# A change to a kernel

A Trainium2 kernel in raw Bass. Each change is traced through the code before it is run; then its result is given, and at the end why.

## The inputs

From the reference program:

~~~python
D_MODEL = 2048
BATCH = 1
SEQ = 256
DEPTH = 1
CHUNK = 64
EPS = 1e-6
M_HEADS = 4
M_DV = 256
M_DQK = 128
M_WIDTH = M_HEADS * M_DV
M_QK_WIDTH = M_HEADS * M_DQK
C_WIDTH = 1024
C_GROUPS = 8
C_KERNEL = 3
D_FF = 5504
F_KERNEL = 3
SPLIT_SIZES = (M_QK_WIDTH, M_QK_WIDTH, M_WIDTH, M_WIDTH, M_HEADS, M_HEADS,
               C_WIDTH, C_WIDTH, C_WIDTH, D_MODEL, D_MODEL)
IN_WIDTH = sum(SPLIT_SIZES)
F_GATE_OFFSET = 2 * M_QK_WIDTH + 2 * M_WIDTH + M_HEADS
DEPTH_2 = 2
N_MIXERS = 2
NORM_EPS = 1e-6
GLA_HEADS = 4
GLA_QK = D_MODEL // 2
GLA_V = D_MODEL
GLA_DK = GLA_QK // GLA_HEADS
GLA_DV = GLA_V // GLA_HEADS
GLA_GATE_RANK = 16
GLA_GATE_TAU = 16.0
GLA_CHUNK = 64
GLA_IN = 2 * GLA_QK + 2 * GLA_V + GLA_GATE_RANK
MLA_HEADS = 16
MLA_Q_RANK = 512
MLA_KV_RANK = 512
MLA_NOPE = 128
MLA_ROPE = 64
MLA_V = 128
MLA_WIDTH = MLA_HEADS * MLA_V
MLA_IN = MLA_Q_RANK + MLA_KV_RANK + MLA_ROPE + MLA_WIDTH
ROPE_THETA = 10000.0
Q_BLOCK = 128
_drawn_inputs = setup_inputs
def setup_inputs(seed=0):
    out = dict(first_inputs(seed))
    for name, value in second_inputs(seed + 1).items():
        if name != "x":
            out[name + "_2"] = value
    return out
def setup_inputs(seed=0):
    import zlib
    import numpy as np
    out = dict(_drawn_inputs(seed))
    spreads = {}
    factors = {'mlstm_head_g': 4.639, 'norm_ffn_g': 2.7, 'ffn_conv_b': 2.699}
    for name, (base, spread) in spreads.items():
        noise = np.random.default_rng([zlib.crc32(name.encode()), seed]).standard_normal(out[name].shape)
        drawn = base * np.exp(spread * noise) if base else spread * noise
        out[name] = __import__('jax').numpy.asarray(drawn.astype(out[name].dtype))
    for name, factor in factors.items():
        out[name] = (out[name] * factor).astype(out[name].dtype)
    return out
~~~

## The kernel

This version passes the check below. Parts that the changes do not touch are left out, as marked.

~~~python
from contextlib import ExitStack
import concourse.bass as bass
from concourse import mybir
P = 128
T = 256
D = 2048
KT = D // P
CHUNK = 64
PI = 3.14159265358979
PI_INSIDE = 3.1415925
EPS = 1e-6
M_HEADS, M_DV, M_DQK = 4, 256, 128
C_TILES = 1024 // P
D_FF = 5504
F_TILES = D_FF // P
# ... lines 16 to 19 left out
UNIT = 1024
RING = 4
# ... lines 22 to 47 left out
def program(nc, x_in, stream_in, params_in, v_bias_in, gk2_in, positions_in, out):
# ... lines 49 to 56 left out
    def count(which, name, i, j):
        start, per = base[name]
        k = start[which] + j
        return k if i is None else i * per[which] + k
# ... lines 61 to 68 left out
    with ctx:
        def sb(name, shape, dt=fp32):
            return ctx.enter_context(nc.sbuf_tensor(name, shape, dt))
        def sem(name):
            return ctx.enter_context(nc.semaphore(name))
# ... lines 74 to 78 left out
        raw = sb("raw", [P, RING, UNIT])
        w_hi = sb("w_hi", [P, RING, UNIT], fp32r)
        w_lo = sb("w_lo", [P, RING, UNIT], fp32r)
        apart = sb("apart", [P, LINE // 4 * 3 // 4])
        n_hi = sb("n_hi", [P, KT, T], fp32r)
        n_lo = sb("n_lo", [P, KT, T], fp32r)
# ... lines 85 to 92 left out
        rstd = sb("rstd", [P, T])
        g_both = sb("g_both", [P, KT])
        ones = sb("ones", [P, P])
        ident = sb("ident", [P, P])
# ... lines 97 to 100 left out
        rcol = sb("rcol", [P, 2])
        eps_eps_col = sb("eps_eps_col", [P, 1])
        std_c = sb("std_c", [P, 8])
        root_c = sb("root_c", [P, 8])
# ... lines 105 to 111 left out
            def place(self, name, shape, dt=fp32):
                n = 4
                for s in shape[1:]:
                    n *= s
                t = nc.alloc_sbuf_tensor_at(name, shape, dt, offset=self.at)
                self.at += -(-n // 32) * 32
                assert self.at <= arena_end, (name, self.at - arena_end)
                return t
# ... lines 120 to 124 left out
        sig_m = a.place("sig_m", [P, T])
        sig_c = a.place("sig_c", [P, T])
# ... lines 127 to 132 stand in the diff
        a = Arena(mixer_temps)
        decay = a.place("decay", [P, 3, P])
# ... lines 135 to 138 left out
        v_bias = a.place("v_bias", [P, M_HEADS, M_DV])
        qT = a.place("qT", [P, T])
        kT = a.place("kT", [P, T])
        vm = a.place("vm", [P, 2, M_DV])
# ... lines 143 to 173 left out
        squares_all = Arena(arena_start).place("squares_all", [P, KT, T])
# ... lines 175 to 253 left out
        diag = a.place("diag", [P, 4, P])
# ... lines 255 to 267 left out
        turns = Arena(sumsq_at).place("turns", [P, T])
        a = Arena(normed_at)
# ... lines 270 to 277 stand in the diff
                if n == name:
                    return par[:, at:at + k]
# ... lines 280 to 288 left out
        def fours(columns):
            return columns.rearrange("p (g m) -> p g m", m=4)
# ... lines 291 to 293 left out
        tok = [pb("tok0"), pb("tok1")]
        att = [pb(f"att{i}") for i in range(4)]
# ... lines 296 to 308 stand in the diff
        cz_ready = sem("cz_ready")
        branch_ready = sem("branch_ready")
# ... lines 311 to 313 left out
        xlo_ready = sem("xlo_ready")
# ... lines 315 to 321 left out
        raw_ready = [sem("raw_ready0"), sem("raw_ready1")]
        hi_ready = sem("hi_ready")
        lo_ready = sem("lo_ready")
        unit_done = sem("unit_done")
# ... lines 326 to 330 left out
        stat_ready = sem("stat_ready")
        std_ready = sem("std_ready")
        rstd_ready = sem("rstd_ready")
# ... lines 334 to 336 left out
        sums_ready = sem("sums_ready")
        cstd_ready = sem("cstd_ready")
        eps_ready = sem("eps_ready")
        diag_ready = sem("diag_ready")
        root_ready = sem("root_ready")
# ... lines 342 to 354 left out
        dve_step = sem("dve_step")
# ... lines 356 to 432 left out
        apv_ready = sem("apv_ready")
        aout_ready = used_sem("aout_ready")
# ... lines 435 to 441 stand in the diff
            return w[:, s, :].rearrange("p (k c) -> p k c", c=P)[:, :, NARROW:P]
        def is_pad(name, i, j):
            return j == 16 + PAD and (name == "latent" or name == "mla" and isinstance(i, int))
        def taken(eng, b, name, i, j):
            eng.wait_ge(acc_taken[b], FREE + count(1 + b, name, i, j + 1))
# ... lines 447 to 450 left out
        class Chain:
# ... lines 452 to 466 left out
            def wait(self):
                self.eng.wait_ge(self.steps, self.n if self.i is None else self.i * self.per + self.n)
# ... lines 469 to 481 stand in the diff
        LATE = 6
        @block.sync
        def _(sp):
            def load_x(g):
                sp.dma_start(x[:, 4 * g:4 * g + 4, :], x_in[:, 4 * g:4 * g + 4, :]).then_inc(x_loaded[g], 16)
            load_x(0)
# ... lines 488 to 499 stand in the diff
            sp.wait_ge(lo_ready, 4)
            sp.dma_start(raw[:, 2:4, :], stream_in[3].rearrange("p (u n) -> p u n", u=2)).then_inc(raw_ready[1], 16)
            def load(n, slot, source):
                sp.wait_ge(lo_ready, 2 * n - 2)
                sp.dma_start(raw[:, 2 * slot:2 * slot + 2, :],
                             stream_in[source].rearrange("p (u n) -> p u n", u=2)).then_inc(raw_ready[slot], 16)
            def load_halves(n, slot, source, half):
                sp.wait_ge(lo_ready, 2 * n - 2)
                sp.dma_start(raw[:, 2 * slot:2 * slot + 2, :],
                             stream_in[source, :, half * UNIT:(half + 1) * UNIT].rearrange("u p n -> p u n"))\
                    .then_inc(raw_ready[slot], 16)
# ... lines 511 to 516 left out
            for c, (pair, half) in enumerate(((0, 0), (1, 0), (2, 0), (0, 1), (1, 1), (2, 1))):
                load_halves(latent_at + c, c % 2, slice(latent_at + 2 * pair, latent_at + 2 * pair + 2), half)
                if c == 3:
                    sp.wait_ge(unit_done, LATENT)
                    for n in range(KEY_CHUNKS):
                        sp.dma_start(key_raw[:, n, :, :].rearrange("p k c -> p (k c)"),
                                     stream_in[latent_at + 8 + n]).then_inc(key_loaded, 16)
# ... lines 524 to 535 left out
            for g in range(KT // 4):
                for half, added in enumerate((x_added_pool, x_added)):
                    tiles = slice(4 * g + 2 * half, 4 * g + 2 * half + 2)
                    sp.wait_ge(added, FREE + g + 1)
                    sp.dma_start(out[:, tiles, :], x[:, tiles, :]).then_inc(stored, 16)
            sp.wait_ge(stored, 16 * (KT // 2))
        @block.tensor
        def _(pe):
            def unit(name, i, j):
                u, s, _ = unit_of(name, i, j)
                pe.wait_ge(lo_ready, u + 1)
                return s
            def bank(b, name, i, j):
                uses = count(1 + b, name, i, j)
                if i is not None or uses:
                    pe.wait_ge(acc_taken[b], FREE + uses)
                return acc[b]
            def tile(out, s, c, hi, lo, k, first, last):
                wc = slice(c * P, (c + 1) * P)
                nc.tensor.matmul(out, w_hi[:, s, wc], hi[:, k, :], start=first, stop=False)
                nc.tensor.matmul(out, w_hi[:, s, wc], lo[:, k, :], start=False, stop=False)
                return nc.tensor.matmul(out, w_lo[:, s, wc], hi[:, k, :], start=False, stop=last)
            def feature_tile(name, i, j, b, use, hi, lo, ready=(), unscaled=None, between=None, within=None):
                o = bank(b, name, i, use)[:, 0:T]
                for n in range(2):
                    s = unit(name, i, j + n)
                    for c in range(8):
                        if unscaled is not None:
                            pe.wait_ge(xlo_ready, UNSCALED[unscaled] * KT + 8 * n + c + 1)
                        if c % 4 == 0:
                            for signal, per in ready:
                                pe.wait_ge(signal, FREE + (8 * n + c + 4) // per)
                        if 8 * n + c == 12 and within is not None:
                            within()
                        last = tile(o, s, c, hi, lo, 8 * n + c, n + c == 0, 8 * n + c == KT - 1)
                    last.then_inc(unit_done, 1)
                    if n == 0 and between is not None:
                        between()
            def token_tiles(name, i, j, units, per_unit, width, hi, lo, k0=0, between=None):
# ... lines 575 to 578 left out
                for n in range(units):
# ... lines 580 to 592 left out
                    last.then_inc(unit_done, 1)
            def split_sum(hi, lo):
                nc.tensor.matmul(att[3][:, 0:T], ones_r[:, :], hi[:, :], start=True, stop=False)
                return nc.tensor.matmul(att[3][:, 0:T], ones_r[:, :], lo[:, :], start=False, stop=True)
            def norm_sum_ffn():
                pe.wait_ge(fsumlo_ready, 1)
                split_sum(fsum_hi, fsum_lo).then_inc(stat_ready, 1)
            def cleared(o):
                nc.tensor.matmul(o, zeros_r[:, :], ones_r[:, 0:2], start=True, stop=False)
            def column_sum(at, source, only=True, last=True):
                for t in range(2):
                    ins = nc.tensor.matmul(att[3][:, at + t:at + t + 1], source[:, t * P:(t + 1) * P],
                                           ones[:, 0:1], start=only, stop=last and (only or t == 1))
                return ins
            def norm_sum(n):
                before = POOLED[n] * KT
                if SUMS[n]:
                    pe.wait_ge(cstd_ready, SUMS[n])
                cleared(att[3][:, 0:2])
                pe.wait_ge(sq_added, FREE + before + KT - 1)
                column_sum(0, sumsq, only=False, last=False)
                pe.wait_ge(sq_ready, before + KT)
                column_sum(0, square[:, 1, :], only=False).then_inc(sums_ready, 1)
# ... lines 616 to 622 stand in the diff
            def narrow_tile(o, s, k):
                both = w_hi[:, s, k % 8 * P:(k % 8 + 1) * P]
                nc.tensor.matmul(o, both, n_hi[:, k, :], start=k == 0, stop=False)
# ... lines 626 to 652 stand in the diff
                for t in range(2):
                    nc.tensor.matmul(att[2][:, t:t + 1], a_row[:, t * P:(t + 1) * P],
                                     ident[0:M_HEADS, bass.ds(i, 1)], start=True, stop=True)
                nc.tensor.matmul(att[1][:, :], ones[0:M_HEADS, :], mm_own[:, i, :], start=True, stop=True)\
                    .then_inc(bcast_ready, 1)
            def decay_scores(i):
                pe.wait_ge(qk_ready, 2 * i + 2)
                nc.tensor.matmul(att[0][:, 0:T], kT[:, 0:P], qT[:, :], start=True, stop=True)
                nc.tensor.matmul(att[0][:, T:T + P], kT[:, P:T], qT[:, P:T], start=True, stop=True)\
                    .then_inc(scores_ready, 1)
            def weighted_values(i):
# ... lines 664 to 666 left out
                pe.wait_ge(tok_taken, FREE + count(3, "mix", i, 1) * 2)
                for v in range(2):
                    o = att[1][:, v * T:(v + 1) * T]
                    vv = slice(v * P, (v + 1) * P)
                    nc.tensor.matmul(o, vm[:, 0, vv], early, start=True, stop=False)
                    nc.tensor.matmul(o[:, P:T], vm[:, 1, vv], late, start=False, stop=True)
                nc.tensor.matmul(att[2][:, 0:T], ones[:, :], early, start=True, stop=False)
                nc.tensor.matmul(att[2][:, P:T], ones[:, :], late, start=False, stop=True)\
                    .then_inc(pv_ready, 1)
            def head_sum(i):
# ... lines 677 to 689 stand in the diff
            decay_scores(0)
            feature_tile("mix", 0, 12, 1, 2, n_hi, n_lo)
            feature_tile("mix", 0, 14, 0, 2, n_hi, n_lo)
            weighted_values(0)
            feature_tile("mix", 0, 16, 1, 3, n_hi, n_lo)
            feature_tile("mix", 0, 18, 0, 3, n_hi, n_lo)
            feature_tile("mix", 0, 20, 1, 4, n_hi, n_lo)
            head_sum(0)
            feature_tile("mix", 0, 22, 0, 4, n_hi, n_lo)
            with pe.Fori(1, M_HEADS) as i:
                feature_tile("mix", i, 0, 1, 0, n_hi, n_lo)
                feature_tile("mix", i, 2, 0, 0, n_hi, n_lo)
                decays(i)
                token_tiles("mix", i, 4, 4, 4, M_DV, n_hi, n_lo)
                decay_scores(i)
                feature_tile("mix", i, 8, 1, 1, n_hi, n_lo)
                weighted_values(i)
                feature_tile("mix", i, 10, 0, 1, n_hi, n_lo)
                feature_tile("mix", i, 12, 1, 2, n_hi, n_lo)
                feature_tile("mix", i, 14, 0, 2, n_hi, n_lo)
                head_sum(i)
                feature_tile("mix", i, 16, 1, 3, n_hi, n_lo)
                feature_tile("mix", i, 18, 0, 3, n_hi, n_lo)
                feature_tile("mix", i, 20, 1, 4, n_hi, n_lo)
                feature_tile("mix", i, 22, 0, 4, n_hi, n_lo)
            with pe.Fori(0, KT // 2) as i:
                for m in range(2):
                    feature_tile("merge", i, 6 * m, 1, 2 * m, n_hi, n_lo)
                    feature_tile("merge", i, 6 * m + 2, 0, 2 * m, n_hi, n_lo)
                    for n, (hi, lo) in enumerate(((hm_hi, hm_lo), (yc_hi, yc_lo))):
# ... lines 720 to 727 left out
                        last.then_inc(unit_done, 1)
# ... lines 729 to 739 left out
            with pe.Fori(0, KT // 2) as i:
                for m in range(2):
                    o = bank(1 - m, "wdown", i, 0)[:, 0:T]
                    for n in range(6):
# ... lines 744 to 747 left out
                        last.then_inc(unit_done, 1)
            def norm_sums_out():
# ... lines 750 to 752 left out
                nc.tensor.matmul(att[3][:, T:2 * T], eps_tile[:, :], sumsq[:, :], start=False, stop=True)\
                    .then_inc(stat_ready, 1)
            o = bank(1, "rank", None, 0)[:, 0:T]
            for n in range(2):
                s = unit("rank", None, n)
                for k in range(8 * n, 8 * n + 8):
                    pe.wait_ge(xlo_ready, UNSCALED["pre0"] * KT + k + 1)
# ... lines 760 to 839 left out
            part_tile(first_out, unit("glaout", 0, 0), range(0, 8), og_hi, og_lo, first=True).then_inc(unit_done, 1)
# ... lines 841 to 845 left out
            part_tile(first_out, late_slot, range(12, 16), og_hi, og_lo, last=True).then_inc(unit_done, 2)
            part_tile(second_out, unit("glaout", 0, 3), range(8, 16), og_hi, og_lo, last=True).then_inc(unit_done, 1)
# ... lines 848 to 852 left out
            def low_ready(k):
                pe.wait_ge(xlo_ready, UNSCALED["pre1"] * KT + k + 1)
# ... lines 855 to 867 left out
            pe.wait_ge(tok_taken, FREE + 2 * count(3, "latent", None, 0))
# ... lines 869 to 878 left out
            for n in range(4):
# ... lines 880 to 882 left out
                last.then_inc(unit_done, 1)
            for n in range(2):
                s = unit("latent", None, 4 + n)
                part_tile(keys[n], s, range(8), n_hi, n_lo, first=True).then_inc(unit_done, 1)
# ... lines 887 to 891 left out
            for pair in ((0, 1), (2, 3)):
                slots = [(6 + n) % RING for n in pair]
                for k in range(12, KT):
                    low_ready(k)
                    for n, s in zip(pair, slots):
                        last = tile(queries[n], s, k - 8, n_hi, n_lo, k, False, k == KT - 1)
                        if k == KT - 1:
                            last.then_inc(unit_done, 1)
            key_out = att[2][:, T:2 * T]
            pe.wait_ge(keylo_ready, 2)
            for k in range(KT):
                nc.tensor.matmul(key_out, key_w[:, k, :], n_hi[:, k, :], start=k == 0, stop=False)
# ... lines 904 to 916 stand in the diff
                pe.wait_ge(lsq_ready, 2 * A_TILES)
                column_sum(6, l_square[:, 2 * A_TILES - 1, :], only=False).then_inc(sums_ready, 1)
            for n in range(2):
                s = unit("latent", None, 10 + n)
                part_tile(keys[n], s, range(8, KT), n_hi, n_lo, last=True).then_inc(unit_done, 1)
# ... lines 922 to 964 left out
            def mla(i):
# ... lines 966 to 968 left out
                last.then_inc(unit_done, 2)
                if first:
                    key_sums()
                pair_tile(i, 2, 1, 0, 0, between=key_root if first else None).then_inc(unit_done, 1)
                pair_tile(i, 3, 0, 1, 0).then_inc(unit_done, 1)
                pair_tile(i, 4, 1, 1, A_TILES).then_inc(unit_done, 1)
                pair_tile(i, 5, 0, 2, A_TILES).then_inc(unit_done, 1)
# ... lines 976 to 984 left out
                pe.wait_ge(tok_taken, FREE + 2 * count(3, "mla", i, 1))
# ... lines 986 to 1005 left out
        def _(act):
# ... lines 1007 to 1010 left out
            def high(u, s, use, pad=False):
                if s % 2 == 0:
                    act.wait_ge(raw_ready[s // 2], 16 * use + 16)
                if not isinstance(u, int) or u >= RING:
                    act.wait_ge(unit_done, u - RING + 1)
                if isinstance(u, int) and u in NARROW_UNITS:
                    nc.scalar.activation(low_columns(w_hi, s), low_columns(raw, s), ACT.Copy).then_inc(hi_ready, 1)
                elif pad:
                    nc.scalar.activation(w_hi[:, s, 0:P], raw[:, s, 0:P], ACT.Copy).then_inc(hi_ready, 1)
                else:
                    nc.scalar.activation(w_hi[:, s, :], raw[:, s, :], ACT.Copy).then_inc(hi_ready, 1)
            def unit_is_done(name, i, j):
                act.wait_ge(unit_done, unit_of(name, i, j)[0] + 1)
# ... lines 1024 to 1029 left out
            def norm_std(n, total=att[3][:, 0:T], bias=eps_col[:, :]):
                act.wait_ge(stat_ready, STAT[n] + 1)
                nc.scalar.activation(std[:, :], total, ACT.Sqrt, bias=bias, scale=1.0 / D)\
                    .then_inc(std_ready, 1)
            def column_root(at, columns, scale, bias):
                return nc.scalar.activation(std_c[:, at:at + columns], att[3][:, at:at + columns], ACT.Sqrt,
                                            bias=bias, scale=scale)
            act.dma_start(par[:, :], params_in).then_inc(loaded, 16)
            eps = eps_col[:, :]
# ... lines 1039 to 1047 left out
            def first_squares(g):
                nc.scalar.activation(squares_all[:, 4 * g:4 * g + 4, :], x[:, 4 * g:4 * g + 4, :],
                                     ACT.Square).then_inc(squares_ready, 1)
            for k in range(KT):
                if k == 2:
                    act.wait_ge(first_loaded, 16)
                    nc.scalar.activation(low_columns(w_hi, 0), low_columns(raw, 0), ACT.Copy).then_inc(hi_ready, 1)
# ... lines 1055 to 1068 stand in the diff
                                     bias=pcols("b_gate")[0:32, :]).then_inc(row_pre, 1)
                chain.link(nc.scalar.activation(f_row[32:64, :], f_row[32:64, :], ACT.Identity,
                                                bias=pcols("b_gate")[32:64, :]))
                chain.link(nc.scalar.activation(f_abs[32:64, :], f_row[32:64, :], ACT.Abs))
            def gate_logs_of_rows():
                chain.link(nc.scalar.activation(f_exp[32:64, :], f_abs[32:64, :], ACT.Exp, scale=-1.0))
                nc.scalar.activation(f_log[32:64, :], f_exp[32:64, :], ACT.Ln, bias=1.0).then_inc(row_log, 1)
            def mix(i):
                first = isinstance(i, int)
                late = LATE if first else 0
                for j in range(24):
                    if j == (12 if first else 5):
                        act.wait_ge(h_ready, FREE + i)
                        act.wait_ge(bcast_ready, i + 1)
                        nc.scalar.activation(a_col[:, :], att[2][:, 0:2], ACT.Copy).then_inc(a_col_ready, 1)
# ... lines 1084 to 1097 left out
                    if j == 16 + late:
                        act.wait_ge(hstat_ready, i + 1)
                        nc.scalar.activation(h_std[:, :], att[3][:, 0:T], ACT.Sqrt, bias=eps,
                                             scale=1.0 / M_DV).then_inc(hstd_ready, 1)
                    if j == (23 if first else 18):
                        act.wait_ge(hm_ready, FREE + 2 * i + 2)
                        nc.scalar.activation(hm_hi[:, bass.ds(2 * i, 2), :], hm[:, :, :], ACT.Copy)\
                            .then_inc(hmhi_ready, 1)
                    if j in (19, 23):
                        n = (j - 19) // 4
                        act.wait_ge(cz_ready, 2 * i + n + 1)
# ... lines 1109 to 1123 stand in the diff
                        gate_logs_of_rows()
                    if j == (7 if first else 1):
                        taken(act, 1, "mix", i, 0)
                        nc.scalar.activation(qT[:, :], qT[:, :], ACT.Identity,
# ... lines 1128 to 1191 left out
            def up_high(i):
                act.wait_ge(fact_ready, FREE + i + 1)
                nc.scalar.activation(f_hi[:, i, :], f_act[:, :], ACT.Copy).then_inc(fhi_ready, 1)
# ... lines 1195 to 1399 left out
            def mla(i):
                first = isinstance(i, int)
                for j in range(16):
# ... lines 1403 to 1409 left out
                    if j == 0:
# ... lines 1411 to 1414 left out
                        if first:
                            act.wait_ge(sums_ready, SUMS["latent_kv"] + 1)
                            column_root(6, 1, 1.0 / A_RANK, e_c[:, 0:1])
                            column_root(7, 1, 1.0 / A_RANK, e_c[:, 1:2]).then_inc(cstd_ready, 1)
                    if j == 7:
                        unit_is_done("mla", i, j)
                        for t in range(2):
                            nc.scalar.activation(va[:, t, :], tok[t][:, :], ACT.Copy).then_inc(tok_taken, 1)
# ... lines 1423 to 1450 left out
        def _(dve):
# ... lines 1452 to 1455 left out
            def rest(u, s, pad=False):
                dve.wait_ge(hi_ready, u + 1)
                if isinstance(u, int) and u in NARROW_UNITS:
                    nc.vector.tensor_tensor(high_columns(w_hi, s), low_columns(raw, s),
                                            low_columns(w_hi, s).bitcast(fp32), ALU.subtract).then_inc(lo_ready, 1)
                elif pad:
                    nc.vector.tensor_tensor(w_lo[:, s, 0:P], raw[:, s, 0:P], w_hi[:, s, 0:P].bitcast(fp32),
                                            ALU.subtract).then_inc(lo_ready, 1)
                else:
                    nc.vector.tensor_tensor(w_lo[:, s, :], raw[:, s, :], w_hi[:, s, :].bitcast(fp32),
                                            ALU.subtract).then_inc(lo_ready, 1)
            def unit_is_done(name, i, j):
                dve.wait_ge(unit_done, unit_of(name, i, j)[0] + 1)
            def norm_rstd(n):
                dve.wait_ge(std_ready, NORM[n] + 1)
                nc.vector.reciprocal(rstd[:, :], std[:, :]).then_inc(rstd_ready, 1)
                dve.wait_ge(rstd_ready, NORM[n] + 1)
            dve.wait_ge(loaded, 16)
            def first_low(k):
                dve.wait_ge(xhi_ready, k + 1)
                nc.vector.scalar_tensor_tensor(
                    out=n_lo[:, k, :], in0=x[:, k, :], scalar=pcols("g_mix")[:, k:k + 1],
                    in1=n_hi[:, k, :].bitcast(fp32), op0=ALU.mult, op1=ALU.subtract).then_inc(xlo_ready, 1)
            def squares_step(n, ready, wide, at):
                dve.wait_ge(squares_ready, ready)
                if n:
                    dve.wait_ge(msum_added, n)
                nc.vector.tensor_tensor(squares_all[:, 0:wide, :], squares_all[:, 0:wide, :],
                                        squares_all[:, at:at + wide, :], ALU.add).then_inc(msum_added, 1)
            for k in range(KT):
                if k == 2:
# ... lines 1487 to 1494 stand in the diff
            split("gates", None, 1)
            nc.vector.tensor_tensor(g_both[:, :], pcols("g_out"), pcols("g_pre0"), ALU.mult)\
# ... lines 1497 to 1499 left out
            def gate_rows():
                dve.wait_ge(gatelow_ready, 1)
                chain.link(nc.vector.tensor_tensor(gate_sum[:, :], att[0][0:NARROW, 0:T], gate_low[:, :], ALU.add))
# ... lines 1503 to 1526 left out
            def angles(part):
# ... lines 1528 to 1533 left out
                elif part == 1:
# ... lines 1535 to 1540 left out
                    chain.link(nc.vector.tensor_scalar(red[:, 1, :], red[:, 0, :], 1.5707963267948966, None,
                                                       ALU.add))
                elif part < 4:
                    compare, edge, turn = ((ALU.is_gt, PI, -2 * PI), (ALU.is_lt, -PI, 2 * PI))[part - 2]
                    chain.link(nc.vector.tensor_scalar(wrap[:, :, :], red[:, :, :], edge, turn, compare,
                                                       ALU.mult))
                    chain.link(nc.vector.tensor_tensor(red[:, :, :], red[:, :, :], wrap[:, :, :], ALU.add))
# ... lines 1548 to 1556 stand in the diff
                chain.link(nc.vector.reciprocal(h_rstd[:, :], h_std[:, :]))
                dve.wait_ge(hmlo_ready, FREE + i)
                dve.wait_ge(sigo_ready, 2 * i + 2)
# ... lines 1560 to 1567 left out
            def scaled_out(name, i, j, b, to):
                unit_is_done(name, i, j)
                nc.vector.tensor_tensor(to, acc[b][:, 0:T], rstd[:, :], ALU.mult).then_inc(acc_taken[b], 1)
            def mix(i):
# ... lines 1572 to 1598 stand in the diff
                            values(i, 1)
                    if j == (12 if first else 8):
                        dve.wait_ge(scores_ready, i + 1)
                        dve.wait_ge(mdecay_ready, i + 1)
                        chain.link(nc.vector.scalar_tensor_tensor(
# ... lines 1604 to 1784 left out
            def gla(i):
# ... lines 1786 to 1794 left out
                for j in range(24):
# ... lines 1796 to 1820 left out
                    if j == (2 if first else 0):
# ... lines 1822 to 1824 left out
                        nc.vector.tensor_tensor(
                            to_end[:, :, :].rearrange("p a (c t) -> p (a c) t", t=CHUNK),
                            b[:, :, CHUNK - 1:CHUNK].to_broadcast([P, 2 * T // CHUNK, CHUNK]), b,
                            ALU.subtract).then_inc(to_end_ready, 1)
# ... lines 1829 to 1865 left out
                    if j == 20:
                        dve.wait_ge(osumhi_ready, i + 1)
                        nc.vector.tensor_tensor(osum_lo[:, :], o_sum[:, :], osum_hi[:, :].bitcast(fp32),
                                                ALU.subtract).then_inc(osumlo_ready, 1)
# ... lines 1870 to 1883 left out
                    if first and j == 3:
                        dve.wait_ge(rcol_made, 1)
                        nc.vector.tensor_copy(rcol[:, :], tok[0][:, 0:2]).then_inc(rcol_ready, 1)
                        dve.wait_ge(std_ready, NORM["out"] + 1)
                        nc.vector.reciprocal(out_rstd[:, :], std[:, :]).then_inc(rstd_ready, 1)
# ... lines 1889 to 1891 left out
            gla(0)
            with dve.Fori(1, G_HEADS) as i:
# ... lines 1894 to 1907 stand in the diff
                dve.wait_ge(acc_taken[0], FREE + total[1])
                both = att[2][:, 0:T].rearrange("p (o t) -> p o t", o=1).to_broadcast([P, 2, T])
                own = [tok[g % 2][:, :].rearrange("p (o t) -> p o t", o=2) for g in range(KT // 4)]
# ... lines 1911 to 1936 left out
            dve.wait_ge(rstd_ready, NORM["out"] + 1)
# ... lines 1938 to 1952 left out
            def scaled_pair(k):
                if k == KT - 2:
                    dve.wait_ge(acc_taken[1], FREE + count(2, "latent", None, 0))
# ... lines 1956 to 1961 left out
            def layer_low(k):
                at = UNSCALED["pre1"] * KT
                dve.wait_ge(xhi_ready, at + k + 1)
                nc.vector.scalar_tensor_tensor(
                    out=n_lo[:, k, :], in0=x[:, k, :], scalar=pcols("g_pre1")[:, k:k + 1],
                    in1=n_hi[:, k, :].bitcast(fp32), op0=ALU.mult, op1=ALU.subtract).then_inc(xlo_ready, 1)
# ... lines 1968 to 2157 left out
        def _(pool):
            chain = Chain(pool, pool_step)
            gp = nc.gpsimd
            def add_squares(n, with_gain=False):
                k = POOLED[n]
# ... lines 2163 to 2170 stand in the diff
                    chain.step(gp.memset(eps_tile[:, :], EPS))
                    chain.link(gp.memset(sumsq_g[:, :], 0.0))
                chain.link(gp.memset(sumsq[:, :], 0.0))
# ... lines 2174 to 2184 left out
                if direct:
                    pool.wait_ge(sums_ready, SUMS[n] + 1)
# ... lines 2187 to 2203 left out
            gp.memset(ones[:, :], 1.0).then_inc(const_ready, 1)
# ... lines 2205 to 2311 left out
def lay_out(a):
# ... lines 2313 to 2320 left out
    at = [0, 0]
# ... lines 2322 to 2374 left out
    for half in range(2):
# ... lines 2376 to 2383 left out
        for half in range(2):
# ... lines 2385 to 2404 left out
    ffn = np.concatenate([a["ffn_conv_w"], a["ffn_conv_b"][None]]).reshape(4, 2, F_TILES, P)
    ffn = ffn.transpose(3, 2, 1, 0).reshape(P, -1)
# ... lines 2407 to 2426 left out
~~~

## The check

Each version is built for the chip and then run in the instruction-level simulator with its race detector on. The run must end, and the outputs must be finite and agree with the reference within bounds. A version can fail by a data race, a semaphore race, a deadlock, NaN or inf, wrong values, a read of memory that it has not written, or a refusal by the build. The simulator fills memory that was never written with NaN and refuses most reads of bytes that still belong to an earlier tile. The race detector takes semaphore waits and drains, with what follows from them, as order. Queue order serves between TensorE's matmuls and transposes, except in the row-tile case below; on another engine it does not order a compute instruction's write after an earlier compute instruction's read, whatever the distance. It also counts as data races, when nothing orders them, two engines on one PSUM bank and 32-partition quadrant, reads included; two matmuls from different row tiles of one tiling mode into one bank and quadrant; and two Pool instructions in which different Q7 cores both read or both write the same 16 partitions, the cores being counted from each operand's start partition. A wait on an engine's compute instruction covers its earlier compute instructions. Most reads of SBUF or PSUM bytes last written under another tensor's name are refused, padding included.

## Change 1, to the kernel above

~~~diff
--- before.py
+++ after.py
@@ -127,6 +127,7 @@
         part_m = a.place("part_m", [P, T])
         part_c = a.place("part_c", [P, T])
         merged = a.place("merged", [P, T])
+        mix_diag = part_m[:, :].rearrange("p (c t) -> p c t", c=2)
         mixer_temps = a.at
         mg_hi = a.place("mg_hi", [P, KT, T], fp32r)
         mg_lo = a.place("mg_lo", [P, KT, T], fp32r)
@@ -270,8 +271,6 @@
         red = a.place("red", [P, 2, T])
         wrap = a.place("wrap", [P, 2, T])
         a = Arena(normed_at)
-        msum_hi = a.place("msum_hi", [P, T], fp32r)
-        msum_lo = a.place("msum_lo", [P, T], fp32r)
         def pcols(name):
             at = 0
             for n, k in PARAMS:
@@ -296,13 +295,10 @@
         loaded = sem("loaded")
         x_loaded = [sem(f"x_loaded{g}") for g in range(KT // 4)]
         first_loaded = sem("first_loaded")
+        third_loaded = sem("third_loaded")
         msum_added = sem("msum_added")
-        msumhi_ready = sem("msumhi_ready")
-        msumlo_ready = sem("msumlo_ready")
         gates_taken = sem("gates_taken")
         gatelow_ready = sem("gatelow_ready")
-        mcol_made = sem("mcol_made")
-        mcol_ready = sem("mcol_ready")
         qk_ready = sem("qk_ready")
         sigo_ready = sem("sigo_ready")
         cc_ready = sem("cc_ready")
@@ -435,7 +431,7 @@
         mohi_ready = sem("mohi_ready")
         molo_ready = used_sem("molo_ready")
         block = ctx.enter_context(nc.Block())
-        NARROW_UNITS = (0, 2, count(0, "rank", None, 0), count(0, "rank", None, 1))
+        NARROW_UNITS = (0, 3, count(0, "rank", None, 0), count(0, "rank", None, 1))
         def low_columns(w, s):
             return w[:, s, :].rearrange("p (k c) -> p k c", c=P)[:, :, 0:NARROW]
         def high_columns(w, s):
@@ -469,13 +465,13 @@
             def link(self, ins):
                 self.step(ins)
                 self.wait()
-        NORM = {n: k for k, n in enumerate(["mix", "ffn", "pre0", "out"])}
-        STAT = {n: k for k, n in enumerate(["mix", "ffn", "out"])}
+        NORM = {n: k for k, n in enumerate(["ffn", "pre0", "out"])}
+        STAT = {n: k for k, n in enumerate(["ffn", "out"])}
         STAT["pre0"] = STAT["out"]
         POOLED = {n: k for k, n in enumerate(["ffn", "out", "post0", "post1"])}
         UNSCALED = {n: k for k, n in enumerate(["mix", "ffn", "pre0", "pre1"])}
-        SUMS = {n: k for k, n in enumerate(["post0", "latent_q", "latent_kv", "post1"])}
-        ROOTS = {"post0": 0, "latent_q": 2, "latent_kv": 6, "post1": 8}
+        SUMS = {n: k for k, n in enumerate(["mix", "post0", "latent_q", "latent_kv", "post1"])}
+        ROOTS = {"mix": 0, "post0": 2, "latent_q": 4, "latent_kv": 8, "post1": 10}
         LATENT = base["latent"][0][0]
         GLAOUT = base["glaout"][0][0]
         PAD = 1
@@ -488,12 +484,13 @@
             sp.dma_start(raw[:, 0, :], stream_in[0, :, 0:UNIT]).then_inc(first_loaded, 16)
             load_x(1)
             sp.dma_start(raw[:, 1, :], stream_in[1, :, 0:UNIT]).then_inc(raw_ready[0], 16)
+            sp.dma_start(raw[:, 2, :], stream_in[2, :, 0:UNIT]).then_inc(third_loaded, 16)
             load_x(2)
             load_x(3)
-            sp.dma_start(raw[:, 2:4, :], stream_in[0:2, :, UNIT:2 * UNIT].rearrange("u p n -> p u n"))\
-                .then_inc(raw_ready[1], 16)
+            sp.dma_start(raw[:, 3, :], stream_in[0, :, UNIT:2 * UNIT]).then_inc(raw_ready[1], 16)
             sp.wait_ge(lo_ready, 2)
-            sp.dma_start(raw[:, 0:2, :], stream_in[2].rearrange("p (u n) -> p u n", u=2)).then_inc(raw_ready[0], 16)
+            sp.dma_start(raw[:, 0:2, :], stream_in[1:3, :, UNIT:2 * UNIT].rearrange("u p n -> p u n"))\
+                .then_inc(raw_ready[0], 16)
             sp.dma_start(v_bias[:, :, :].rearrange("p h v -> p (h v)"),
                          v_bias_in.to_broadcast([P, M_HEADS * M_DV])).then_inc(bias_loaded, 16)
             sp.dma_start(pos_i[:, :], positions_in.to_broadcast([P, T])).then_inc(pos_loaded, 16)
@@ -616,7 +613,7 @@
             def root(n, o, columns):
                 for c in range(columns):
                     pe.wait_ge(diag_ready, ROOTS[n] + c + 1)
-                    last = nc.tensor.matmul(o[:, c * P:(c + 1) * P], ones[:, :], diag[:, c, :],
+                    last = nc.tensor.matmul(o[:, c * P:(c + 1) * P], ones[:, :], (mix_diag if n == "mix" else diag)[:, c, :],
                                             start=True, stop=True)
                 last.then_inc(root_ready, 1)
             pe.wait_ge(const_ready, 4)
@@ -626,27 +623,27 @@
                 return nc.tensor.matmul(o, both, n_lo[:, k, :], start=False, stop=k == KT - 1)
             o_gates = att[0][:, 0:T]
             o_query = bank(1, "mix", 0, 0)[:, 0:T]
-            pe.wait_ge(lo_ready, 1)
-            for k in range(8):
-                pe.wait_ge(xlo_ready, k + 1)
-                last = narrow_tile(o_gates, 0, k)
-            last.then_inc(unit_done, 1)
-            pe.wait_ge(lo_ready, 2)
-            for k in range(8):
-                last = tile(o_query, 1, k, n_hi, n_lo, k, k == 0, False)
-            last.then_inc(unit_done, 1)
-            pe.wait_ge(lo_ready, 4)
-            for k in range(8, KT):
-                pe.wait_ge(xlo_ready, k + 1)
-                last = narrow_tile(o_gates, 2, k)
-                if k == KT - 1:
+            o_key = bank(0, "mix", 0, 0)[:, 0:T]
+            for half in range(2):
+                ks = range(8 * half, 8 * half + 8)
+                u = 3 * half
+                pe.wait_ge(lo_ready, u + 1)
+                for k in ks:
+                    pe.wait_ge(xlo_ready, k + 1)
+                    last = narrow_tile(o_gates, u % RING, k)
+                last.then_inc(unit_done, 1)
+                for o in (o_query, o_key):
+                    u += 1
+                    pe.wait_ge(lo_ready, u + 1)
+                    for k in ks:
+                        last = tile(o, u % RING, k % 8, n_hi, n_lo, k, k == 0, k == KT - 1)
                     last.then_inc(unit_done, 1)
-                last = tile(o_query, 3, k - 8, n_hi, n_lo, k, False, k == KT - 1)
-            last.then_inc(unit_done, 1)
             def mix_sum(n):
+                if n == 1:
+                    pe.wait_ge(msum_added, 5)
+                    column_sum(0, squares_all[:, 0, :]).then_inc(sums_ready, 1)
                 if n == 2:
-                    pe.wait_ge(msumlo_ready, 1)
-                    split_sum(msum_hi, msum_lo).then_inc(stat_ready, 1)
+                    root("mix", att[2], 2)
             def decays(i):
                 pe.wait_ge(rows_ready, 1)
                 pe.wait_ge(h_ready, FREE + i)
@@ -677,13 +674,7 @@
                 pe.wait_ge(hsum_ready, i + 1)
                 nc.tensor.matmul(att[3][:, 0:T], ones[:, :], h_sum[:, :], start=True, stop=True)\
                     .then_inc(hstat_ready, 1)
-            feature_tile("mix", 0, 2, 0, 0, n_hi, n_lo)
             token_tiles("mix", 0, 4, 4, 4, M_DV, n_hi, n_lo, between=mix_sum)
-            pe.wait_ge(rstd_ready, NORM["mix"] + 1)
-            for t in range(2):
-                last = nc.tensor.matmul(att[3][:, T + t:T + t + 1], rstd[0:1, t * P:(t + 1) * P], ones[0:1, 0:1],
-                                        start=True, stop=True)
-            last.then_inc(mcol_made, 1)
             feature_tile("mix", 0, 8, 1, 1, n_hi, n_lo)
             feature_tile("mix", 0, 10, 0, 1, n_hi, n_lo)
             decays(0)
@@ -904,13 +895,13 @@
                 last = nc.tensor.matmul(key_out, key_w[:, k, :], n_lo[:, k, :], start=False, stop=k == KT - 1)
             last.then_inc(key_done, 1)
             def query_sums():
-                pe.wait_ge(cstd_ready, 1)
+                pe.wait_ge(cstd_ready, SUMS["latent_q"])
                 pe.wait_ge(squares_added, 5)
                 column_sum(2, squares_all[:, 0, :])
                 pe.wait_ge(lsq_added, 2)
                 column_sum(4, l_square[:, 0, :]).then_inc(sums_ready, 1)
             def key_sums():
-                pe.wait_ge(cstd_ready, 2)
+                pe.wait_ge(cstd_ready, SUMS["latent_kv"])
                 cleared(att[3][:, 6:8])
                 pe.wait_ge(lsq_added, 4)
                 column_sum(6, l_square[:, A_TILES, :], only=False, last=False)
@@ -1055,14 +1046,18 @@
                 if k == 6:
                     act.wait_ge(raw_ready[0], 16)
                     nc.scalar.activation(w_hi[:, 1, :], raw[:, 1, :], ACT.Copy).then_inc(hi_ready, 1)
-                if k == 12:
-                    high(2, 2, 0)
-                    high(3, 3, 0)
+                if k == 8:
+                    act.wait_ge(third_loaded, 16)
+                    nc.scalar.activation(w_hi[:, 2, :], raw[:, 2, :], ACT.Copy).then_inc(hi_ready, 1)
+                if k == 14:
+                    act.wait_ge(raw_ready[1], 16)
+                    nc.scalar.activation(low_columns(w_hi, 3), low_columns(raw, 3), ACT.Copy).then_inc(hi_ready, 1)
                 first_high(k)
             split("gates", None, 0)
             split("gates", None, 1)
             for g in range(KT // 4):
                 first_squares(g)
+            nc.scalar.activation(std_c[:, 0:1], eps, ACT.Sqrt)
             def gate_rows():
                 act.wait_ge(gates_taken, 2)
                 nc.scalar.activation(i_row[0:32, :], i_row[0:32, :], ACT.Identity,
@@ -1109,15 +1104,13 @@
                         nc.scalar.activation(yc_hi[:, 2 * i + n, :], cz[:, :], ACT.Copy)\
                             .then_inc(ychi_ready, 1)
                     split("mix", i, j)
-                    if first and j == 0:
-                        act.wait_ge(msum_added, 5)
-                        nc.scalar.activation(msum_hi[:, :], squares_all[:, 0, :], ACT.Copy)\
-                            .then_inc(msumhi_ready, 1)
-                    if first and j == 3:
-                        act.wait_ge(unit_done, 3)
+                    if first and j == 1:
+                        act.wait_ge(sums_ready, SUMS["mix"] + 1)
+                        column_root(0, 2, 1.0 / D, eps).then_inc(cstd_ready, 1)
+                    if first and j == 2:
+                        act.wait_ge(unit_done, 4)
                         nc.scalar.activation(gate_low[:, :], att[0][NARROW:P, 0:T], ACT.Copy)\
                             .then_inc(gatelow_ready, 1)
-                        norm_std("mix")
                     if first and j == 6:
                         gate_rows()
                     if first and j == 7:
@@ -1487,8 +1480,9 @@
                     rest(0, 0)
                 if k == 6:
                     rest(1, 1)
-                if k == 12:
+                if k == 8:
                     rest(2, 2)
+                if k == 14:
                     rest(3, 3)
                 first_low(k)
             split("gates", None, 0)
@@ -1548,9 +1542,17 @@
                 else:
                     nc.vector.tensor_scalar(red[:, :, :], red[:, :, :], -PI_INSIDE, PI_INSIDE, ALU.max, ALU.min)\
                         .then_inc(rope_red, 1)
+            def roots(n, at, columns):
+                dve.wait_ge(cstd_ready, SUMS[n] + 1)
+                chain.link(nc.vector.reciprocal(root_c[:, at:at + columns], std_c[:, at:at + columns]))
+                for c in range(columns):
+                    nc.vector.tensor_scalar((mix_diag if n == "mix" else diag)[:, c, :], ident[:, :], root_c[:, at + c:at + c + 1], None,
+                                            ALU.mult).then_inc(diag_ready, 1)
+            def root_is_ready(n):
+                dve.wait_ge(root_ready, SUMS[n] + 1)
             def values(i, t):
                 nc.vector.scalar_tensor_tensor(
-                    out=vm[:, t, :], in0=tok[t][:, 0:M_DV], scalar=rcol[:, t:t + 1], in1=v_bias[:, i, :],
+                    out=vm[:, t, :], in0=tok[t][:, 0:M_DV], scalar=root_c[:, t:t + 1], in1=v_bias[:, i, :],
                     op0=ALU.mult, op1=ALU.add).then_inc(tok_taken, 1)
             def head_out(i):
                 dve.wait_ge(hstd_ready, i + 1)
@@ -1572,27 +1574,24 @@
                 first = isinstance(i, int)
                 late = LATE if first else 0
                 for j in range(24):
-                    if first and j == 1:
+                    if first and j == 0:
                         squares_step(2, 4, 4, 12)
                         squares_step(3, 4, 2, 2)
                         squares_step(4, 4, 1, 1)
-                        dve.wait_ge(msumhi_ready, 1)
-                        nc.vector.tensor_tensor(msum_lo[:, :], squares_all[:, 0, :],
-                                                msum_hi[:, :].bitcast(fp32), ALU.subtract)\
-                            .then_inc(msumlo_ready, 1)
+                    if first and j == 2:
+                        roots("mix", 0, 2)
+                    if first and j == 3:
+                        root_is_ready("mix")
+                        chain.link(nc.vector.tensor_copy(rstd[:, :], att[2][:, 0:T]))
                     if first and j == 4:
-                        norm_rstd("mix")
                         gate_rows()
                     if j == (4 if first else 1):
-                        scaled_out("mix", i, 1, 1, qT[:, :])
+                        scaled_out("mix", i, 2 if first else 1, 1, qT[:, :])
                     if j == (5 if first else 3):
                         scaled_out("mix", i, 3, 0, kT[:, :])
                     if j == 7:
                         unit_is_done("mix", i, j)
                         if first:
-                            dve.wait_ge(mcol_made, 1)
-                            nc.vector.tensor_copy(rcol[:, :], att[3][:, T:T + 2]).then_inc(mcol_ready, 1)
-                            dve.wait_ge(mcol_ready, 1)
                             dve.wait_ge(bias_loaded, 16)
                         values(i, 0)
                         if first:
@@ -1894,14 +1893,6 @@
                 chain.again(i)
                 gla(i)
             chain.done(G_HEADS)
-            def roots(n, at, columns):
-                dve.wait_ge(cstd_ready, SUMS[n] + 1)
-                chain.link(nc.vector.reciprocal(root_c[:, at:at + columns], std_c[:, at:at + columns]))
-                for c in range(columns):
-                    nc.vector.tensor_scalar(diag[:, c, :], ident[:, :], root_c[:, at + c:at + c + 1], None,
-                                            ALU.mult).then_inc(diag_ready, 1)
-            def root_is_ready(n):
-                dve.wait_ge(root_ready, SUMS[n] + 1)
             def add_last_normed():
                 roots("post1", 0, 2)
                 root_is_ready("post1")
@@ -2163,8 +2154,7 @@
                 direct = n in SUMS
                 if direct:
                     pool.wait_ge(stat_ready, STAT["out"] + 1)
-                    if SUMS[n]:
-                        pool.wait_ge(sums_ready, SUMS[n])
+                    pool.wait_ge(sums_ready, SUMS[n])
                 else:
                     pool.wait_ge(stat_ready, STAT[n])
                 if with_gain:
~~~

### Trace

**1. The hunks.**
- Arena: `mix_diag` is a [P,2,128] view of `part_m`. `msum_hi`/`msum_lo` go.
- Semaphores: `third_loaded` added; `msumhi_ready`, `msumlo_ready`, `mcol_made`, `mcol_ready` removed.
- `NARROW_UNITS` has 3 in place of 2. `NORM`, `STAT` lose "mix". `SUMS`, `ROOTS` gain it.
- SP: slots 2 and 3 load separately; slots 0:2 then take the second halves of stream rows 1 and 2.
- PE: `root` picks `mix_diag`; new loop over units 0 to 5; `mix_sum` uses `att[3]` and `att[2]`; one feature tile and the `rstd` transposes go; two `cstd_ready` waits renumbered.
- ACT: splits at k = 8 and 14, a loose Sqrt into `std_c[:, 0:1]`, `column_root` at j = 1, `gate_low` at j = 2.
- DVE: splits moved, squares at j = 0, roots at j = 2, `rstd` copy at j = 3, `values` reads `root_c`.
- Pool: unconditional `sums_ready` wait.

**2. Do units match slots and stream halves?** The old program used unit 0 for gates, 1 for query, 2 for gates, 3 for query, 4 and 5 for key (`feature_tile("mix", 0, 2, ...)`), so mix j is unit 2 + j. The new order is gates, query, key, gates, query, key. Slot 0 holds row 0 first half, slot 1 row 1, slot 2 row 2, slot 3 row 0 second half. The reload `stream_in[1:3, :, UNIT:2 * UNIT]` puts the query half in slot 0 (unit 4) and the key half in slot 1 (unit 5). The PE loop with half = 1 has u = 3, 4, 5, so `u % RING` = 3, 0, 1. These agree.

**3. Could a load overwrite a slot early, or a semaphore be met by the wrong DMA?** `raw_ready[0]` gets 16 from unit 1's load. Its next DMA waits `lo_ready` 2, which DVE reaches only after ACT has waited for 16. `raw_ready[1]` gets 16 from slot 3, and its second DMA waits `lo_ready` 4, after `rest(3, 3)`. `high` with use 1 asks for 32 in both cases. `third_loaded` has one DMA. The Trainium skill warns against two DMAs in flight on one semaphore, and here they never overlap.

**4. Narrow unit 3.** ACT at k = 14 writes the low columns of slot 3. DVE `rest(3, 3)` waits `hi_ready` 4, finds 3 in `NARROW_UNITS`, and fills the high columns. `narrow_tile(o_gates, 3, k)` reads both for k = 8..15 after `lo_ready` 4. Unit 2, now full width, gets a full `w_hi` and a full `w_lo`.

**5. PE accumulation.** Query: k = 0 starts, k = 7 continues, k = 15 stops, in `acc[1]`. Key does the same in `acc[0]`, gates in `att[0]`. The three groups open together are in three different banks, so one group's first matmul clears none of another's bits. `xlo_ready` is awaited for each k by the gates pass before query and key read it.

**6. Is there a cycle at the start?** `split` by its use works four units ahead: gates 0 and 1 split units 4 and 5 (`unit_done` 1 and 2), mix j = 0 splits unit 6 (`unit_done` 3), j = 1 unit 7, j = 2 unit 8. Unit 0 done needs only the k loop's splits, so units 4 and 5 follow. ACT at j = 1 splits unit 7, then waits `sums_ready` 1. PE's `mix_sum(1)` needs at most units 6 and 7 plus `msum_added` 5, which DVE supplies at j = 0. DVE at j = 2 waits `cstd_ready` 1, already past `rest` of unit 7. `mix_sum(2)` needs `diag_ready` 2 and at most unit 8. DVE waits `root_ready` at j = 3, after unit 8's split. The place of `between` inside `token_tiles` is left out, but a call before or after unit n closes either way.

**7. Are gates read when complete?** ACT waits `unit_done` 4, which is unit 3, the last gates unit. It reads partitions from NARROW up of `att[0]`. DVE's read of the lower ones follows `gatelow_ready`. PE next writes `att[0]` in `decay_scores(0)` behind `qk_ready`.

**8. The loose Sqrt.** Does `nc.scalar.activation(std_c[:, 0:1], eps, ACT.Sqrt)` race with `column_root(0, 2, ...)`, which writes the same column? It carries no increment. ACT's following split of unit 6 increments `hi_ready` to 7, DVE's `rest` waits for that and raises `lo_ready` to 7, PE waits that for unit 6 ahead of `mix_sum(1)`, and ACT waits `sums_ready`. A wait on a later ACT instruction covers the Sqrt, so the write pair is ordered. Its read of `eps_col` follows ACT's wait on `unit_done`, which follows PE's `const_ready` 4. The memsets counted in those 4 are partly left out; the old `norm_std` reached `eps_col` through the same PE wait.

**9. Sum and roots.** `column_sum(0, squares_all[:, 0, :])` gives token sums in `att[3]` columns 0 and 1: lhsT [128,128], rhs [128,1], both fp32. `column_root` makes sqrt(sum/D + eps). `roots` inverts with a chain wait before `root_c` is used as a scalar, and scales `ident`. `ident` has no direct DVE wait, but `cstd_ready` follows `sums_ready`, which follows PE's constants wait. `ones` times the diagonal broadcasts 1/std along columns of `att[2]`, and `chain.link` closes the copy to `rstd` ahead of its use at j = 4.

**10. `mix_diag` bytes.** Written and read under the name `part_m`. Does `squares_all` (16 KiB from `arena_start`) reach it? Lines 120 to 124 are left out; the merge phase's `hm_hi`, `hm_lo`, `yc_hi`, `yc_lo` are otherwise unplaced and would fill 32 KiB before `sig_m`. Even an overlap would only touch squares already summed by PE, since `roots` follows `sums_ready`. `part_m`'s later writes follow DVE's `root_ready` wait.

**11. `att[2]`, `att[3]` reuse.** `decays(0)` writes `att[2]` after `rows_ready`, made from gate rows that DVE starts at j = 4, past the linked copy. `head_sum(0)` writes `att[3]` after `hsum_ready`, far behind `cstd_ready`.

**12. Operands of query, key, value.** `scaled_out` waits mix 2 → unit 4 → `unit_done` 5, the end of the query; key waits 6. `values` reads `root_c[:, t]`, token on partition, the form `rcol` had. Columns 0 and 1 of `root_c` are next written by `roots("post0")`, long after PE has waited on `tok_taken`.

**13. Counts.** `diag_ready`: mix 2, post0 to 4, latent_q to 8, latent_kv to 10; `ROOTS` agrees. `cstd_ready` before `latent_q` is 2 and before `latent_kv` 3, as `SUMS` gives. Pool's wait for post0 becomes 1, already met. `stat_ready` and `std_ready` lose the one "mix" increment and the tables lose one entry.

**14. Weighing.** No step leaves a fault. The riskiest new access is the unsignalled write of `std_c[:, 0:1]`, closed by the `hi_ready` 7, `lo_ready` 7, `sums_ready` path into `act.wait_ge(sums_ready, SUMS["mix"] + 1)`. Remaining doubt lies in left-out lines that might hold unrenumbered literals or alias `part_m`. The forecast is a pass.

Verdict before the run: it passes the check (chance of passing: 86 in 100).

### Result

The version passed the check.

## Why change 1 passed

A near version failed with a data race:

~~~text
RaceCondition: Single-core race (core 0)
WRITE(diag_169) without proper synchronization with prior op WRITE(gate_low_98) which is Activation instruction #35, but this WRITE is only synchronized with Activation instructions through #33.
Prior Instruction I-6149 : ACT Activation wait:S[unit_done]>=4 out=[dt.float32@gate_low_98_set:[[256, 64], [1, 256]]] in=[dt.float32@att0_set+32768:[[512, 64], [1, 256]], 0, 1, 0] func=ActivationFunctionType.Copy  update:S[gatelow_ready]++1
[cut]
~~~

From that version to this one:

~~~diff
--- before.py
+++ after.py
@@ -128,4 +128,5 @@
         part_c = a.place("part_c", [P, T])
         merged = a.place("merged", [P, T])
+        mix_diag = part_m[:, :].rearrange("p (c t) -> p c t", c=2)
         mixer_temps = a.at
         mg_hi = a.place("mg_hi", [P, KT, T], fp32r)
@@ -613,5 +614,5 @@
                 for c in range(columns):
                     pe.wait_ge(diag_ready, ROOTS[n] + c + 1)
-                    last = nc.tensor.matmul(o[:, c * P:(c + 1) * P], ones[:, :], diag[:, c, :],
+                    last = nc.tensor.matmul(o[:, c * P:(c + 1) * P], ones[:, :], (mix_diag if n == "mix" else diag)[:, c, :],
                                             start=True, stop=True)
                 last.then_inc(root_ready, 1)
@@ -895,5 +896,5 @@
             last.then_inc(key_done, 1)
             def query_sums():
-                pe.wait_ge(cstd_ready, 1)
+                pe.wait_ge(cstd_ready, SUMS["latent_q"])
                 pe.wait_ge(squares_added, 5)
                 column_sum(2, squares_all[:, 0, :])
@@ -901,5 +902,5 @@
                 column_sum(4, l_square[:, 0, :]).then_inc(sums_ready, 1)
             def key_sums():
-                pe.wait_ge(cstd_ready, 2)
+                pe.wait_ge(cstd_ready, SUMS["latent_kv"])
                 cleared(att[3][:, 6:8])
                 pe.wait_ge(lsq_added, 4)
@@ -1546,5 +1547,5 @@
                 chain.link(nc.vector.reciprocal(root_c[:, at:at + columns], std_c[:, at:at + columns]))
                 for c in range(columns):
-                    nc.vector.tensor_scalar(diag[:, c, :], ident[:, :], root_c[:, at + c:at + c + 1], None,
+                    nc.vector.tensor_scalar((mix_diag if n == "mix" else diag)[:, c, :], ident[:, :], root_c[:, at + c:at + c + 1], None,
                                             ALU.mult).then_inc(diag_ready, 1)
             def root_is_ready(n):
~~~

The fragile place is where the new diagonal is stored. DVE writes it in `roots("mix", 0, 2)` at j = 2, having waited on `cstd_ready`, which ACT raises at j = 1 in `column_root(0, 2, 1.0 / D, eps)`. ACT copies the low gate rows into `gate_low` later, at j = 2, and `cstd_ready` says nothing about that copy.

The near version stored the mix diagonal in `diag`, a tile of a later phase. Its run names the pair: WRITE(diag_169) against ACT's write of `gate_low`, Activation #35, with the sync reaching only #33. The printed order fits #33 as `column_root`, with the split of unit 8 between; that numbering is likely. So the two names share arena bytes, and no wait orders the writes.

The line that cures it is `mix_diag = part_m[:, :].rearrange("p (c t) -> p c t", c=2)`. `part_m` is placed before `mixer_temps = a.at`, whereas the mixer's temporaries start at `Arena(mixer_temps)`. The placement of `gate_low` is left out; that it lies there is likely. The matmul in `root` and the `tensor_scalar` in `roots` both choose `mix_diag`, so writer and reader agree. The deciding rule, from the message and the stated check, is that two engines' writes to the same bytes need a semaphore path.

On a chip. No chip run of this version is shown, and a pass in the simulator leaves that open.

The trace in hindsight. The forecast was right. Step 10 came nearest: it placed `mix_diag` in `part_m`, but of the other tiles tested it only against `squares_all` and never asked about `gate_low`, the tile that the near run names. Step 14 ranked the unsignalled write of `std_c[:, 0:1]` as riskiest; its path through `hi_ready` 7, `lo_ready` 7 and `sums_ready` 1 holds, but the near failure lay elsewhere. The counts of steps 6 and 13 recount correctly, `diag_ready` 2, 4, 8, 10 included. Step 10's 32 KiB before `sig_m` was a guess on left-out lines, and step 8 leaned on left-out memsets. The pass settles the doubts about unrenumbered literals and about an alias of `part_m` for the simulator only.

To carry over. When a computation moves into an earlier phase of a kernel with overlaid arenas, check each scratch tile it brings along against the tiles live in that phase, and find the wait or drain that orders the new write after their last access, the writing engine's own accesses included.
